# A change to a kernel

A Trainium2 kernel in Tile for eight cores. Each change is traced through the code before it is run; then its result is given, and at the end why.

## The inputs

From the reference program:

~~~python
D_MODEL = 4096
BATCH = 1
SEQ = 256
DEPTH = 1
POOL_WINDOWS = (2, 4, 8, 16)
POOL_GROUPS = 4
POOL_WIDTH = D_MODEL // 2
POOL_GROUP_DIM = POOL_WIDTH // POOL_GROUPS
HEAD_DIM = 128
N_Q_HEADS = D_MODEL // 256
N_KV_HEADS = N_Q_HEADS // 4
GQA_GROUP = N_Q_HEADS // N_KV_HEADS
NSA_WIDTH = N_Q_HEADS * HEAD_DIM
KV_WIDTH = N_KV_HEADS * HEAD_DIM
N_NSA_BRANCHES = 3
CMP_BLOCK = 32
CMP_STRIDE = 16
SLC_BLOCK = 64
SLC_TOPK = 16
WINDOW = 512
Q_BLOCK = 128
N_MERGE = 2
IN_WIDTHS = (POOL_WIDTH, POOL_WIDTH, NSA_WIDTH, NSA_WIDTH, KV_WIDTH, KV_WIDTH, KV_WIDTH, KV_WIDTH, KV_WIDTH, KV_WIDTH, N_NSA_BRANCHES * N_Q_HEADS, N_MERGE * D_MODEL)
IN_WIDTH = 2 * POOL_WIDTH + 2 * NSA_WIDTH + 6 * KV_WIDTH + N_NSA_BRANCHES * N_Q_HEADS + N_MERGE * D_MODEL
EPS = 1e-6
NEG_INF = -1e30
FORCED_SCORE = 1e6
kernel_name = 'hybrid_pool_nsa_gated_trunk'
_drawn_inputs = setup_float32
def setup_float32(seed: int = 0) -> dict:
    key = jax.random.key(0)
    ks = jax.random.split(key, 16)
    def nrm(k, shape, s):
        return jax.random.normal(k, shape, jnp.float32) * s
    return {
        'x': nrm(ks[0], (BATCH, SEQ, D_MODEL), 1.0),
        'norm_g': 1.0 + nrm(ks[1], (DEPTH, D_MODEL), 0.02),
        'w_in': nrm(ks[2], (DEPTH, D_MODEL, IN_WIDTH), D_MODEL ** -0.5),
        'merge_bias': nrm(ks[3], (DEPTH, N_MERGE, D_MODEL), 0.01),
        'pool_w': nrm(ks[4], (DEPTH, POOL_GROUPS, POOL_GROUP_DIM, POOL_GROUP_DIM), POOL_GROUP_DIM ** -0.5),
        'pool_scale': 1.0 + nrm(ks[5], (DEPTH, POOL_WIDTH), 0.1),
        'q_norm_g': 1.0 + nrm(ks[6], (DEPTH, HEAD_DIM), 0.02),
        'k_norm_g': 1.0 + nrm(ks[7], (DEPTH, N_NSA_BRANCHES, HEAD_DIM), 0.02),
        'cmp_pe': nrm(ks[8], (DEPTH, 2, CMP_BLOCK, HEAD_DIM), 0.1),
        'cmp_w1': nrm(ks[9], (DEPTH, 2, CMP_BLOCK * HEAD_DIM, HEAD_DIM), (CMP_BLOCK * HEAD_DIM) ** -0.5),
        'cmp_b1': nrm(ks[10], (DEPTH, 2, HEAD_DIM), 0.01),
        'cmp_w2': nrm(ks[11], (DEPTH, 2, HEAD_DIM, HEAD_DIM), HEAD_DIM ** -0.5),
        'w_pool_up': nrm(ks[12], (DEPTH, POOL_WIDTH, D_MODEL), POOL_WIDTH ** -0.5),
        'w_nsa_up': nrm(ks[13], (DEPTH, NSA_WIDTH, D_MODEL), NSA_WIDTH ** -0.5),
        'w_out': nrm(ks[14], (DEPTH, D_MODEL, D_MODEL), D_MODEL ** -0.5),
    }
def setup_float32(seed=0):
    import zlib
    import numpy as np
    out = dict(_drawn_inputs(seed))
    spreads = {}
    factors = {'norm_g': 6.14,
     'merge_bias': 36.201,
     'q_norm_g': 8.0,
     'k_norm_g': 8.0,
     'cmp_pe': 6.917,
     'cmp_b1': 27.772}
    for name, (base, spread) in spreads.items():
        noise = np.random.default_rng([zlib.crc32(name.encode()), seed]).standard_normal(out[name].shape)
        drawn = base * np.exp(spread * noise) if base else spread * noise
        out[name] = jnp.asarray(drawn.astype(out[name].dtype))
    for name, factor in factors.items():
        out[name] = (out[name] * factor).astype(out[name].dtype)
    return out
def setup_inputs():
    return {k: jnp.asarray(v).astype(jnp.bfloat16) for k, v in setup_float32(0).items()}
~~~

## The kernel

This version passes the check below.

~~~python
from contextlib import ExitStack
import ml_dtypes
import numpy as np
from concourse import bass, mybir
F32 = mybir.dt.float32
F16 = mybir.dt.float16
ENG = mybir.EngineType
BF = mybir.dt.bfloat16
ALU = mybir.AluOpType
ACTF = mybir.ActivationFunctionType
AX = mybir.AxisListType
EPS = 1e-6
NEG = -1e30
T = 256
KT = 32
C_PU, C_PZ, C_Q, C_NZ, C_KV, C_G, C_M = 0, 2048, 4096, 6144, 8192, 11264, 11312
FA, FP = 3, 5
POOLF0 = 4 * FA * 128
def input_shard_spec():
    return {}
def const_tables():
    p = np.arange(128)[:, None]
    f = np.zeros((4, 128, 4 + 2 + 512 + 32 + 128 + 5), np.float32)
    for h in range(4):
        for j in range(4):
            f[h, :, j] = 2.0 ** (-8.0 * (4 * h + j + 1) / 16)
    f[:, :, 4] = (np.arange(128) >= 31)[None]
    f[:, :, 5] = 1.0
    for t in range(2):
        tok = t * 128 + p
        key = np.arange(256)[None]
        f[:, :, 6 + t * 256:6 + (t + 1) * 256] = np.where(key <= tok, key - tok, NEG)
        end = np.arange(15)[None] * 16 + 31
        f[:, :, 518 + t * 16:518 + t * 16 + 15] = np.where(end <= tok, end - tok, NEG)
    f[:, :, 550:678] = np.eye(128)
    for h in range(4):
        for i in range(5):
            f[h, :, 678 + i] = 1.0 if (h * 5 + i) // 4 in (1, 3) else 0.0
    ident = np.eye(128).astype(ml_dtypes.bfloat16)
    a = np.zeros((4, 128, 2, 256), np.float64)
    for g, w in enumerate((2, 4, 8, 16)):
        for t in range(256):
            lo = max(t + 1 - w, 0)
            for s in range(lo, t + 1):
                a[g, s % 128, s // 128, t] += 1.0 / (t + 1 - lo)
            a[g, t % 128, t // 128, t] -= 1.0
    return f, ident, a.reshape(4, 128, 512).astype(ml_dtypes.bfloat16)
def kernel(tc, ins, outs):
    nc = tc.nc
    x = ins["x"][0]
    w_in = ins["w_in"][0]
    w_pu = ins["w_pool_up"][0]
    w_nu = ins["w_nsa_up"][0]
    w_o = ins["w_out"][0]
    out = outs[0][0]
    cf, cid, ca = const_tables()
    cf_d = nc.inline_tensor(cf, name="cf")
    cid_d = nc.inline_tensor(cid, name="cid")
    ca_d = nc.inline_tensor(ca, name="ca")
    with ExitStack() as es:
        P = es.enter_context(tc.sbuf_pool(name="main", bufs=1))
        xgT = P.tile([128, KT, T], BF, name="xgT")
        every = P.tile([128, 8, 4, T], BF, name="every")
        mine = P.tile([128, 4, T], BF, name="mine")
        yk = P.tile([128, 2 * 8 * FP * 128], BF, name="yk")
        yall = [yk[:, i * 5120:(i + 1) * 5120].rearrange("p (s a f) -> p s a f", s=8, a=FP) for i in range(2)]
        kvall = yk[:].bitcast(F16).rearrange("p (s u f) -> p s u f", s=8, u=5)
        kvunit = yk[:].bitcast(F16).rearrange("p (u f) -> p u f", u=40)
        ymine = [P.tile([128, FP, 128], BF, name=f"ymine{i}") for i in range(2)]
        osz = [(0, 0, 512), (1, 0, 256), (1, 256, 256)]
        xo = P.tile([128, 8192], BF, name="xo")
        xall = xo[:].rearrange("p (c t f) -> p c t f", c=8, t=2)
        oall = [xo[:, o * 8:(o + n) * 8].rearrange("p (r f) -> p r f", r=8) for o, n in ((0, 512), (512, 256), (768, 256))]
        omine = [P.tile([128, n], BF, name=f"omine{i}") for i, (_, _, n) in enumerate(osz)]
        kcall = P.tile([128, 8, 16], F16, name="kcall")
        kcmine = P.tile([128, 16], F16, name="kcmine")
        xres = P.tile([128, 2, 512], BF, name="xres")
        gvec = P.tile([32, 128], BF, name="gvec")
        gT = P.tile([128, 32], F32, name="gT")
        vecs = P.tile([128, 128], BF, name="vecs")
        vT = P.tile([128, 128], F32, name="vT")
        ident = P.tile([128, 128], BF, name="ident")
        identf = P.tile([128, 128], F32, name="identf")
        ss = P.tile([128, 2, 8], F32, name="ss")
        rstd = P.tile([128, 2], F32, name="rstd")
        rstd_bc = P.tile([128, T], F32, name="rstd_bc")
        mh = P.tile([128, 2, FP], F32, name="mh")
        th = P.tile([128, 2, FP, T], BF, name="th")
        pg = P.tile([128, FP, 128], F32, name="pg")
        mhalf = P.tile([128, 16], F32, name="mhalf")
        nc.vector.memset(mhalf[:], -0.5)
        nc.vector.memset(kcmine[:], 0.0)
        warm = P.tile([128, 512], BF, name="warm")
        nc.vector.memset(warm[:], 0.0)
        xc = [xall[:, c] for c in range(8)]
        def xload(c):
            nc.sync.dma_start(out=xc[c], in_=x[:, c * 512:(c + 1) * 512].rearrange("(t p) c -> p t c", p=128))
        nc.scalar.dma_start(out=gvec[:], in_=ins["norm_g"][0, :].rearrange("(k p) -> k p", p=128))
        nc.scalar.dma_start(out=ident[:], in_=cid_d[:, :])
        xload(0)
        xload(1)
        with tc.psum_pool(name="warmp", bufs=1) as WP:
            wps = WP.tile([128, 512], F32, name="wps")
            for i in range(9):
                nc.tensor.matmul(wps[:], lhsT=warm[:, 0:128], rhs=warm[:], start=True, stop=True)
        pid = nc.partition_id()
        h = pid // 2
        with tc.collective(replica_groups=[list(range(8))], sems=10,
                           shared_outs=[every[:], kcall[:], yk[:], xo[:]]) as cc:
            s_kc, s_gp, s_kv = cc.sems[0:3]
            s_y = cc.sems[3:5]
            s_o = cc.sems[5:8]
            s_gn = cc.sems[8:10]
            def program(attn):
                nf = FA if attn else FP
                f0 = h * (FA * 128) if attn else h * (FP * 128) + POOLF0
                with ExitStack() as st:
                    S = st.enter_context(tc.sbuf_pool(name="arm", bufs=1))
                    W = st.enter_context(tc.sbuf_pool(name="w", bufs=8))
                    TMP = st.enter_context(tc.sbuf_pool(name="tmp", bufs=2))
                    nmm = 4 if attn else 6
                    MM = st.enter_context(tc.psum_pool(name="mm", bufs=nmm))
                    MS = st.enter_context(tc.psum_pool(name="ms", bufs=8 - nmm))
                    st.enter_context(tc.manual_schedule(engines={ENG.PE, ENG.Activation, ENG.DVE, ENG.SP, ENG.Pool}))
                    def bank():
                        return MM.tile([128, 512], F32, name="mm", tag="mm")
                    def misc(dt=F32):
                        return MS.tile([128, 512 if dt == F32 else 1024], dt, name="ms", tag="ms")
                    def wtile():
                        return W.tile([128, 4096], BF, name="wt", tag="wt")
                    def chunks(n, ncol):
                        m = 4096 // ncol
                        return [(k, min(m, n - k)) for k in range(0, n, m)]
                    def rows(src, r0, nk, c0, ncol):
                        return src[r0:r0 + nk * 128, bass.ds(c0, ncol)].rearrange("(k p) c -> p k c", p=128)
                    def wload(src, r0, c0, ncol, nk):
                        v = wtile()[:, :nk * ncol].rearrange("p (k c) -> p k c", k=nk)
                        nc.sync.dma_start(out=v, in_=rows(src, r0, nk, c0, ncol))
                        return v
                    def fill(gen, n):
                        for _ in range(n):
                            if next(gen, None) is None:
                                return
                    def drain(gen):
                        for _ in gen:
                            pass
                    mb = ins["merge_bias"][0]
                    loads = [(1, ins["q_norm_g"][:, :]), (3, ins["k_norm_g"][0]), (2, ins["cmp_b1"][0])]
                    V_QG, V_KG, V_B1, V_PE, V_SC, V_MB = 0, 1, 4, 6, 38, 42
                    ci = 1 if attn else 0
                    loads += [(32, ins["cmp_pe"][0, ci])]
                    loads += [(4, ins["pool_scale"][0, bass.ds(h * 512, 512)].rearrange("(k p) -> k p", p=128))]
                    for m in range(2):
                        loads += [(nf, mb[m, bass.ds(f0, nf * 128)].rearrange("(k p) -> k p", p=128))]
                    r = 0
                    for n, src in loads:
                        nc.gpsimd.dma_start(out=vecs[r:r + n, :], in_=src)
                        r += n
                    nv = r
                    nc.gpsimd.dma_start(out=identf[:], in_=cf_d[0, :, 550:678])
                    if attn:
                        cst = S.tile([128, 683], F32, name="cst")
                        nc.gpsimd.dma_start(out=cst[:], in_=cf_d[bass.ds(h, 1), :, :].rearrange("o p c -> p (o c)"))
                    else:
                        am = S.tile([128, 2, 256], BF, name="am")
                        nc.gpsimd.dma_start(out=am[:].rearrange("p a b -> p (a b)"), in_=ca_d[bass.ds(h, 1), :, :].rearrange("o p c -> p (o c)"))
                    wc = []
                    c_first = (C_Q if attn else C_PU)
                    for c in range(8):
                        if c > 1:
                            xload(c)
                        if c % 2 == 0:
                            wc.append(wtile()[:].rearrange("p (k c) -> p k c", k=8))
                        nc.sync.dma_start(out=wc[-1][:, (c % 2) * 4:(c % 2) * 4 + 4, :], in_=rows(w_in, c * 512, 4, h * 512 + c_first, 512))
                    psv = misc(BF)
                    nc.tensor.transpose(psv[:, 0:32], gvec[:], ident[0:32, 0:32])
                    nc.vector.tensor_copy(gT[:], psv[:, 0:32])
                    def xtrans(c):
                        ps = misc(BF)
                        for k in range(4):
                            for t in range(2):
                                nc.tensor.transpose(ps[:, k * 256 + t * 128:k * 256 + t * 128 + 128], xc[c][:, t, k * 128:(k + 1) * 128], ident[:])
                        for k in range(4):
                            kt = c * 4 + k
                            if k % 2 == 0:
                                nc.vector.tensor_scalar(out=xgT[:, kt, :], in0=ps[:, k * 256:(k + 1) * 256], scalar1=gT[:, kt:kt + 1], scalar2=None, op0=ALU.mult)
                            else:
                                nc.scalar.activation(xgT[:, kt, :], ps[:, k * 256:(k + 1) * 256], ACTF.Copy, scale=gT[:, kt:kt + 1])
                    def xsq(c):
                        junk = TMP.tile([128, 512], BF, name="junk", tag="junk")
                        nc.scalar.activation(junk[:], xc[c][:, 0, :], ACTF.Square, accum_out=ss[:, 0, c:c + 1])
                        junk2 = TMP.tile([128, 512], BF, name="junk2", tag="junk2")
                        nc.vector.tensor_tensor_reduce(out=junk2[:], in0=xc[c][:, 1, :], in1=xc[c][:, 1, :], scale=1.0, scalar=0.0, op0=ALU.mult, op1=ALU.add, accum_out=ss[:, 1, c:c + 1])
                    def mm_t(acc, wk, kt, nb):
                        for i in range(nb):
                            nc.tensor.matmul(acc[i // 2][:, (i % 2) * 256:(i % 2) * 256 + 256], lhsT=wk[:, i * 128:(i + 1) * 128], rhs=xgT[:, kt, :],
                                             start=(kt == 0 and i % 2 == 0), stop=(kt == 31), skip_group_check=True)
                    def mm_tok(acc, wk, kt, ncol):
                        for t in range(2):
                            nc.tensor.matmul(acc[t][:, 0:ncol], lhsT=xgT[:, kt, t * 128:(t + 1) * 128], rhs=wk[:, 0:ncol], start=(kt == 0), stop=(kt == 31))
                    def half_of(acc, i):
                        return acc[i // 2][:, (i % 2) * 256:(i % 2) * 256 + 256]
                    acc = [misc(), misc()] if attn else [bank(), bank()]
                    xtrans(0)
                    xsq(0)
                    for c in range(8):
                        if c < 7:
                            xtrans(c + 1)
                            xsq(c + 1)
                        if c == 2:
                            psv = misc(BF)
                            nc.tensor.transpose(psv[:, :nv], vecs[:nv, :], ident[:nv, :nv])
                            nc.vector.tensor_copy(vT[:, :nv], psv[:, :nv])
                            nc.vector.tensor_scalar(out=mh[:, :, :nf], in0=vT[:, V_MB:V_MB + 2 * nf].rearrange("p (m f) -> p m f", m=2), scalar1=0.5, scalar2=None, op0=ALU.mult)
                        for k in range(4):
                            kt = c * 4 + k
                            (mm_t if attn else mm_tok)(acc, wc[c // 2][:, kt % 8, :], kt, 4 if attn else 512)
                    def group_t(src, src_c, ncol, post, parts=None):
                        nb = ncol // 128
                        acc = [bank() for _ in range((nb + 1) // 2)]
                        for k0, nk in chunks(32, ncol):
                            if parts is None:
                                wv = wload(src, k0 * 128, src_c, ncol, nk)
                            else:
                                wv = wtile()[:, :nk * ncol].rearrange("p (k c) -> p k c", k=nk)
                                for i, c0 in enumerate(parts):
                                    nc.sync.dma_start(out=wv[:, :, i * 128:(i + 1) * 128], in_=rows(src, k0 * 128, nk, c0, 128))
                            for k in range(nk):
                                mm_t(acc, wv[:, k, :], k0 + k, nb)
                                yield 1
                        for i in range(nb):
                            post(i, half_of(acc, i))
                    sz = S.tile([128, 4, T], F32, name="sz")
                    def post_z(i, ps):
                        zs = TMP.tile([128, T], F32, name="zs", tag="zs")
                        nc.vector.tensor_tensor(zs[:], ps, rstd_bc[:], op=ALU.mult)
                        tz = TMP.tile([128, T], F32, name="tz", tag="tz")
                        nc.scalar.activation(tz[:], zs[:], ACTF.Tanh, scale=0.5)
                        nc.vector.scalar_tensor_tensor(out=sz[:, i, :], in0=tz[:], scalar=1.0, in1=zs[:], op0=ALU.add, op1=ALU.mult)
                    def rstd_calc(zg):
                        s2 = S.tile([128, 2], F32, name="s2")
                        nc.vector.tensor_reduce(out=s2[:], in_=ss[:], axis=AX.X, op=ALU.add)
                        nc.vector.tensor_scalar(out=s2[:], in0=s2[:], scalar1=1.0 / 4096, scalar2=EPS, op0=ALU.mult, op1=ALU.add)
                        nc.gpsimd.tensor_tensor(rstd[:], s2[:], mhalf[:, 0:2], op=ALU.pow)
                        rb = S.tile([128, 2, 128], F32, name="rb")
                        for t in range(2):
                            nc.vector.tensor_copy(rb[:, t, :], rstd[:, t:t + 1].broadcast_to([128, 128]))
                        fill(zg, 12)
                        psr = misc()
                        for t in range(2):
                            nc.tensor.matmul(psr[:, t * 128:(t + 1) * 128], lhsT=rb[:, t, :], rhs=identf[:], start=True, stop=True)
                        nc.vector.tensor_copy(rstd_bc[:], psr[:, 0:256])
                    def mgroups():
                        for m in range(2):
                            def post_m(i, ps, m=m):
                                ms = TMP.tile([128, T], F32, name="ms_", tag="zs")
                                nc.vector.tensor_tensor(ms[:], ps, rstd_bc[:], op=ALU.mult)
                                nc.scalar.activation(th[:, m, i, :], ms[:], ACTF.Tanh, scale=0.5, bias=mh[:, m, i:i + 1])
                            yield from group_t(w_in, C_M + m * 4096 + f0, nf * 128, post_m)
                    def hidden(ckv):
                        Mt = S.tile([128, 32, 16], BF, name="Mt")
                        cv = ckv[:].rearrange("p (n l) -> p l n", l=16)
                        for hf in range(2):
                            nc.vector.tensor_tensor(Mt[:, hf * 16:(hf + 1) * 16, 0:15], cv[:, :, hf:hf + 15],
                                                    vT[:, V_PE + hf * 16:V_PE + hf * 16 + 16].rearrange("p (l o) -> p l o", o=1).broadcast_to([128, 16, 15]), op=ALU.add)
                        return Mt
                    def hidden_mm(Mt, w1):
                        psh = misc()
                        for l in range(32):
                            nc.tensor.matmul(psh[:, 0:15], lhsT=w1[:, l, :], rhs=Mt[:, l, 0:15], start=(l == 0), stop=(l == 31))
                        hs = S.tile([128, 16], F32, name="hs")
                        nc.vector.tensor_scalar(out=hs[:, 0:15], in0=psh[:, 0:15], scalar1=vT[:, V_B1 + ci:V_B1 + ci + 1], scalar2=None, op0=ALU.add)
                        ht = S.tile([128, 16], F32, name="ht")
                        nc.scalar.activation(ht[:, 0:15], hs[:, 0:15], ACTF.Tanh, scale=0.5)
                        nc.vector.tensor_scalar(out=ht[:, 0:15], in0=ht[:, 0:15], scalar1=0.5, scalar2=0.5, op0=ALU.mult, op1=ALU.add)
                        hid = S.tile([128, 16], BF, name="hid")
                        nc.vector.tensor_tensor(hid[:, 0:15], ht[:, 0:15], hs[:, 0:15], op=ALU.mult)
                        return hid
                    def w12():
                        w1 = wtile()[:].rearrange("p (l c) -> p l c", l=32)
                        nc.sync.dma_start(out=w1, in_=ins["cmp_w1"][0, ci].rearrange("(l p) c -> p l c", p=128))
                        w2 = S.tile([128, 128], BF, name="w2")
                        nc.sync.dma_start(out=w2[:], in_=ins["cmp_w2"][0, ci])
                        return w1, w2
                    kg = S.tile([128, 3], F32, name="kg")
                    if attn:
                        qh = S.tile([128, 4, T], BF, name="qh")
                        ql = S.tile([128, 4, T], BF, name="ql")
                        sq = S.tile([128, 4, T], BF, name="sq")
                        akv = [[bank(), bank()], [misc(), misc()]]
                        gt = S.tile([128, 2, 4, 3], F32, name="gt")
                        kvmine = S.tile([128, 5, 2, 128], F16, name="kvmine")
                        def kvgroup():
                            for k0, nk in chunks(32, 652):
                                wv = wtile()[:, :nk * 652].rearrange("p (k c) -> p k c", k=nk)
                                nc.sync.dma_start(out=wv[:, :, 0:640], in_=rows(w_in, k0 * 128, nk, h * 640 + C_KV + 512, 640))
                                nc.sync.dma_start(out=wv[:, :, 640:652], in_=rows(w_in, k0 * 128, nk, h * 12 + C_G, 12))
                                for k in range(nk):
                                    kt = k0 + k
                                    for t in range(2):
                                        for i, (c0, n) in enumerate(((0, 384), (384, 268))):
                                            nc.tensor.matmul(akv[i][t][:, 0:n], lhsT=xgT[:, kt, t * 128:(t + 1) * 128], rhs=wv[:, k, c0:c0 + n], start=(kt == 0), stop=(kt == 31))
                                    yield 1
                        def kvp(u, t):
                            return akv[0][t][:, u * 128:(u + 1) * 128] if u < 3 else akv[1][t][:, (u - 3) * 128:(u - 2) * 128]
                        for j in range(4):
                            a = half_of(acc, j)
                            nc.scalar.activation(sq[:, j, :], a, ACTF.Square)
                            nc.vector.tensor_copy(qh[:, j, :], a)
                            nc.vector.tensor_tensor(ql[:, j, :], a, qh[:, j, :], op=ALU.subtract)
                        kvg = kvgroup()
                        rstd_calc(kvg)
                        nc.vector.tensor_scalar(out=kg[:], in0=vT[:, V_KG:V_KG + 3], scalar1=vT[:, V_QG:V_QG + 1], scalar2=None, op0=ALU.mult)
                        r2 = S.tile([128, 2], F32, name="r2")
                        nc.vector.tensor_tensor(r2[:], rstd[:], rstd[:], op=ALU.mult)
                        rh = S.tile([128, 2], F32, name="rh")
                        nc.vector.tensor_scalar(out=rh[:], in0=rstd[:], scalar1=0.5, scalar2=None, op0=ALU.mult)
                        ones = S.tile([128, 1], BF, name="ones")
                        nc.vector.memset(ones[:], 1.0)
                        psn = misc()
                        for i in range(4):
                            for t in range(2):
                                nc.tensor.matmul(psn[:, i * 2 + t:i * 2 + t + 1], lhsT=sq[:, i, t * 128:(t + 1) * 128], rhs=ones[:], start=True, stop=True)
                        cn = S.tile([128, 4, 2], F32, name="cn")
                        cq = S.tile([128, 4, 2], F32, name="cq")
                        def rms_coef(dst, ssq, tmp, n, mul):
                            nc.vector.tensor_tensor(tmp, ssq, r2[:].rearrange("p (o b) -> p o b", o=1).broadcast_to([128, n, 2]), op=ALU.mult)
                            nc.vector.tensor_scalar(out=tmp, in0=tmp, scalar1=1.0 / 128, scalar2=EPS, op0=ALU.mult, op1=ALU.add)
                            nc.gpsimd.tensor_tensor(dst, tmp, mhalf[:, 0:n * 2].rearrange("p (a b) -> p a b", b=2), op=ALU.pow)
                        rms_coef(cq[:], psn[:, 0:8].rearrange("p (a b) -> p a b", b=2), cn[:], 4, None)
                        nc.vector.tensor_tensor(cq[:], cq[:], rstd[:].rearrange("p (o b) -> p o b", o=1).broadcast_to([128, 4, 2]), op=ALU.mult)
                        nc.vector.tensor_scalar(out=cq[:], in0=cq[:], scalar1=128.0 ** -0.5, scalar2=None, op0=ALU.mult)
                        bias = S.tile([128, 4, 512], F32, name="bias")
                        bc = S.tile([128, 4, 32], F32, name="bc")
                        for j in range(4):
                            nc.gpsimd.tensor_scalar(out=bc[:, j, :], in0=cst[:, 518:550], scalar1=cst[:, j:j + 1], scalar2=None, op0=ALU.mult)
                            nc.gpsimd.tensor_scalar(out=bias[:, j, :], in0=cst[:, 6:518], scalar1=cst[:, j:j + 1], scalar2=None, op0=ALU.mult)
                        drain(kvg)
                        ksq = S.tile([128, 5, 2], F32, name="ksq")
                        for u in range(5):
                            junk = TMP.tile([128, 512], BF, name="junk", tag="junk")
                            nc.scalar.activation(junk[:, 0:128], kvp(u, 0), ACTF.Square, accum_out=ksq[:, u, 0:1])
                            kcp = TMP.tile([128, T], F32, name="kcp", tag="zs")
                            nc.vector.tensor_copy(kcp[:, 0:128], kvp(u, 1))
                            junk2 = TMP.tile([128, 512], BF, name="junk2", tag="junk2")
                            nc.vector.tensor_tensor_reduce(out=junk2[:, 0:128], in0=kcp[:, 0:128], in1=kcp[:, 0:128], scale=1.0, scalar=0.0, op0=ALU.mult, op1=ALU.add, accum_out=ksq[:, u, 1:2])
                        for t in range(2):
                            nc.scalar.activation(gt[:, t, :, :].rearrange("p a b -> p (a b)"), akv[1][t][:, 256:268], ACTF.Tanh, scale=rh[:, t:t + 1])
                        nc.vector.tensor_scalar(out=gt[:], in0=gt[:], scalar1=0.5, scalar2=0.5, op0=ALU.mult, op1=ALU.add)
                        kn = S.tile([128, 5, 2], F32, name="kn")
                        ck = S.tile([128, 5, 2], F32, name="ck")
                        rms_coef(ck[:], ksq[:], kn[:], 5, None)
                        nc.vector.tensor_scalar(out=ck[:], in0=ck[:], scalar1=-1.0, scalar2=None, op0=ALU.add)
                        nc.vector.tensor_tensor(ck[:], ck[:], cst[:, 678:683].rearrange("p (a o) -> p a o", o=1).broadcast_to([128, 5, 2]), op=ALU.mult)
                        for t in range(2):
                            nc.vector.tensor_scalar(out=ck[:, :, t], in0=ck[:, :, t], scalar1=1.0, scalar2=rstd[:, t:t + 1], op0=ALU.add, op1=ALU.mult)
                        for u in range(5):
                            nc.scalar.activation(kvmine[:, u, 0, :], kvp(u, 0), ACTF.Copy, scale=ck[:, u, 0:1])
                            nc.vector.tensor_scalar(out=kvmine[:, u, 1, :], in0=kvp(u, 1), scalar1=ck[:, u, 1:2], scalar2=None, op0=ALU.mult)
                        cc.remote_dma_broadcast_einops(kvall, kvmine[:].rearrange("p u t f -> p u (t f)"), remote_sem=s_kv, repeat="R p u f -> S p R u f")
                        drain(group_t(w_in, h * 512 + C_NZ, 512, post_z))
                        w1, w2 = w12()
                        mg = mgroups()
                        fill(mg, 4)
                        cc.wait_inc(s_kv, 8, acquire=[kvall])
                        cc.wait_inc(s_kc, 8, acquire=[kcall[:]])
                        kcT = S.tile([128, 1, 16], F16, name="kcT")
                        nc.vector.tensor_copy(kcT[:], kcall[:, bass.ds(h * 2 + 1, 1), :])
                        kv = S.tile([128, 5, T], F16, name="kv")
                        for p, e in ((1, 0), (3, 1), (0, 0), (2, 1), (4, 0)):
                            g = h + 4 * p
                            src = kvunit[:, bass.ds(g + (g // 5) * 5, 1), :].rearrange("p o f -> p (o f)")
                            if e == 0:
                                nc.vector.tensor_copy(kv[:, p, :], src)
                            else:
                                nc.scalar.copy(kv[:, p, :], src)
                        identh = S.tile([128, 128], F16, name="identh")
                        nc.vector.tensor_copy(identh[:], ident[:])
                        def qk(ps, j, t, rhs):
                            nc.tensor.matmul(ps, lhsT=qh[:, j, t * 128:(t + 1) * 128], rhs=rhs, start=True, stop=False)
                            nc.tensor.matmul(ps, lhsT=ql[:, j, t * 128:(t + 1) * 128], rhs=rhs, start=False, stop=True)
                        psS = misc()
                        for j in range(4):
                            for t in range(2):
                                o = (j * 2 + t) * 16
                                qk(psS[:, o:o + 15], j, t, kcT[:, 0, 0:15])
                        pkt = misc(F16)
                        for i, p in enumerate((1, 3, 0)):
                            for t in range(2):
                                nc.tensor.transpose(pkt[:, i * 256 + t * 128:i * 256 + t * 128 + 128], kv[:, p, t * 128:(t + 1) * 128], identh[:])
                        kT = S.tile([128, 2, T], F16, name="kT")
                        for i in range(2):
                            nc.vector.tensor_scalar(out=kT[:, i, :], in0=pkt[:, i * 256:(i + 1) * 256], scalar1=kg[:, 1 + i:2 + i], scalar2=None, op0=ALU.mult)
                        cvv = S.tile([128, T], BF, name="cvv")
                        nc.scalar.copy(cvv[:], pkt[:, 512:768])
                        sc = S.tile([128, 4, 2, 16], F32, name="sc")
                        for j in range(4):
                            for t in range(2):
                                o = (j * 2 + t) * 16
                                nc.vector.scalar_tensor_tensor(out=sc[:, j, t, 0:15], in0=psS[:, o:o + 15], scalar=cq[:, j, t:t + 1], in1=bc[:, j, t * 16:t * 16 + 15], op0=ALU.mult, op1=ALU.add)
                        scv = sc[:].rearrange("p j t n -> p (j t) n")[:, :, 0:15]
                        mc = S.tile([128, 8], F32, name="mc")
                        nc.vector.tensor_reduce(out=mc[:], in_=scv, axis=AX.X, op=ALU.max)
                        nc.vector.tensor_tensor(scv, scv, mc[:].rearrange("p (a o) -> p a o", o=1).broadcast_to([128, 8, 15]), op=ALU.subtract)
                        nc.scalar.activation(scv, scv, ACTF.Exp)
                        fill(mg, 6)
                        sbs = {}
                        def stA(j):
                            for t in range(2):
                                K = 128 * (t + 1)
                                ps = misc()
                                v = ps[:, 0:2 * K].rearrange("p (b k) -> p b k", b=2)
                                for b in range(2):
                                    qk(v[:, b, :], j, t, kT[:, b, 0:K])
                                sbs[j, t] = v
                        def stB1(j):
                            for t in range(2):
                                K = 128 * (t + 1)
                                sb = TMP.tile([128, 2, K], F32, name="sb", tag=f"sb{t}")
                                nc.vector.scalar_tensor_tensor(out=sb[:], in0=sbs[j, t], scalar=cq[:, j, t:t + 1],
                                                               in1=bias[:, j:j + 1, t * 256:t * 256 + K].broadcast_to([128, 2, K]), op0=ALU.mult, op1=ALU.add)
                                nm = TMP.tile([128, 2], F32, name="nm", tag=f"nm{t}")
                                nc.vector.tensor_reduce(out=nm[:], in_=sb[:], axis=AX.X, op=ALU.max, negate=True)
                                sums = TMP.tile([128, 2], F32, name="sums", tag=f"sums{t}")
                                for b in range(2):
                                    nc.scalar.activation(sb[:, b, :], sb[:, b, :], ACTF.Exp, bias=nm[:, b:b + 1], accum_out=sums[:, b:b + 1])
                                sbs[j, t] = (sb, sums)
                        def stB2(j):
                            for t in range(2):
                                K = 128 * (t + 1)
                                sb, sums = sbs[j, t]
                                nc.vector.reciprocal(sums[:], sums[:])
                                nc.vector.tensor_tensor(sums[:], sums[:], gt[:, t, j, 1:3], op=ALU.mult)
                                pb = TMP.tile([128, 2, K], BF, name="pb", tag=f"pb{t}")
                                for b in range(2):
                                    nc.vector.tensor_scalar(out=pb[:, b, :], in0=sb[:, b, :], scalar1=sums[:, b:b + 1], scalar2=None, op0=ALU.mult)
                                sbs[j, t] = pb
                        def stC(j):
                            pt = misc(BF)
                            for t in range(2):
                                pb = sbs[j, t]
                                for b in range(2):
                                    for kb_ in range(t + 1):
                                        o = b * 384 + (t * 128 if kb_ == 0 else 256)
                                        nc.tensor.transpose(pt[:, o:o + 128], pb[:, b, kb_ * 128:(kb_ + 1) * 128], ident[:])
                                nc.tensor.transpose(pt[0:15, 768 + t * 128:768 + (t + 1) * 128], pcb[:, j * 2 + t, 0:15], ident[:])
                            ptb = TMP.tile([128, 1024], BF, name="ptb", tag="ptb")
                            nc.scalar.copy(ptb[:, 0:768], pt[:, 0:768])
                            nc.scalar.copy(ptb[0:15, 768:1024], pt[0:15, 768:1024])
                            sbs[j] = ptb
                        def stD(j):
                            ptb = sbs[j]
                            po = misc()
                            nc.tensor.matmul(po[:, 0:256], lhsT=vc[0:15, :], rhs=ptb[0:15, 768:1024], start=True, stop=False)
                            for b in range(2):
                                nc.tensor.matmul(po[:, 0:256], lhsT=kv[:, 2 + 2 * b, 0:128], rhs=ptb[:, b * 384:b * 384 + 256], start=False, stop=False)
                                nc.tensor.matmul(po[:, 128:256], lhsT=kv[:, 2 + 2 * b, 128:256], rhs=ptb[:, b * 384 + 256:b * 384 + 384], start=False, stop=(b == 1))
                            nc.vector.scalar_tensor_tensor(out=mine[:, j, :], in0=po[:, 0:256], scalar=0.5, in1=sz[:, j, :], op0=ALU.mult, op1=ALU.mult)
                        stA(0)
                        stB1(0)
                        Mt = hidden(cvv)
                        fill(mg, 4)
                        sm = S.tile([128, 8], F32, name="sm")
                        nc.vector.tensor_reduce(out=sm[:], in_=scv, axis=AX.X, op=ALU.add)
                        nc.vector.reciprocal(sm[:], sm[:])
                        smv = sm[:].rearrange("p (j t) -> p j t", t=2)
                        for t in range(2):
                            nc.vector.scalar_tensor_tensor(out=smv[:, :, t], in0=smv[:, :, t], scalar=cst[:, 4 + t:5 + t], in1=gt[:, t, :, 0], op0=ALU.mult, op1=ALU.mult)
                        pcb = S.tile([128, 8, 16], BF, name="pcb")
                        nc.vector.tensor_tensor(pcb[:, :, 0:15], scv, sm[:].rearrange("p (a o) -> p a o", o=1).broadcast_to([128, 8, 15]), op=ALU.mult)
                        stB2(0)
                        stA(1)
                        stB1(1)
                        hid = hidden_mm(Mt, w1)
                        fill(mg, 4)
                        psc = misc()
                        nc.tensor.matmul(psc[0:15, 0:128], lhsT=hid[:, 0:15], rhs=w2[:], start=True, stop=True)
                        vc = S.tile([16, 128], BF, name="vc")
                        nc.vector.tensor_copy(vc[0:15, :], psc[0:15, 0:128])
                        for j in range(4):
                            stC(j)
                            if j < 3:
                                stB2(j + 1)
                            if j < 2:
                                stA(j + 2)
                                stB1(j + 2)
                            fill(mg, 5)
                            stD(j)
                            if j % 2 == 1:
                                cc.remote_dma_broadcast_einops(every[:, :, j - 1:j + 1, :], mine[:, j - 1:j + 1, :], remote_sem=s_gn[j // 2], repeat="R p a f -> S p R a f")
                        drain(mg)
                    else:
                        u = S.tile([128, 2, 512], BF, name="u")
                        zg = group_t(w_in, h * 512 + C_PZ, 512, post_z)
                        rstd_calc(zg)
                        nc.vector.tensor_scalar(out=kg[:], in0=vT[:, V_KG:V_KG + 3], scalar1=vT[:, V_QG:V_QG + 1], scalar2=None, op0=ALU.mult)
                        sch = S.tile([128, 4], F32, name="sch")
                        nc.vector.tensor_scalar(out=sch[:], in0=vT[:, V_SC:V_SC + 4], scalar1=0.5, scalar2=None, op0=ALU.mult)
                        for t in range(2):
                            nc.scalar.activation(u[:, t, :], acc[t][:], ACTF.Copy, scale=rstd[:, t:t + 1])
                        drain(zg)
                        ckk = S.tile([128, T], BF, name="ckk")
                        def post_k(i, ps):
                            nc.vector.tensor_tensor(ckk[:], ps, rstd_bc[:], op=ALU.mult)
                        kgp = group_t(w_in, None, 128, post_k, parts=(h * 128 + C_KV,))
                        w1, w2 = w12()
                        pw = S.tile([128, 4, 512], BF, name="pw")
                        nc.sync.dma_start(out=pw[:], in_=ins["pool_w"][0, bass.ds(h, 1), :, :].rearrange("o (k p) c -> p (o k) c", p=128))
                        mT = S.tile([128, 4, T], BF, name="mT")
                        for fb in range(4):
                            ps = misc()
                            nc.tensor.matmul(ps[:, 0:256], lhsT=u[:, 0, fb * 128:(fb + 1) * 128], rhs=am[:, 0, :], start=True, stop=False)
                            nc.tensor.matmul(ps[:, 128:256], lhsT=u[:, 1, fb * 128:(fb + 1) * 128], rhs=am[:, 1, 128:256], start=False, stop=True)
                            nc.vector.tensor_copy(mT[:, fb, :], ps[:, 0:256])
                            fill(kgp, 8)
                        drain(kgp)
                        Mt = hidden(ckk)
                        for ob in range(4):
                            ps = misc()
                            for k in range(4):
                                nc.tensor.matmul(ps[:, 0:256], lhsT=pw[:, k, ob * 128:(ob + 1) * 128], rhs=mT[:, k, :], start=(k == 0), stop=(k == 3))
                            nc.vector.scalar_tensor_tensor(out=mine[:, ob, :], in0=ps[:, 0:256], scalar=sch[:, ob:ob + 1], in1=sz[:, ob, :], op0=ALU.mult, op1=ALU.mult)
                        cc.wait_inc(s_kv, 8, acquire=[kvall])
                        seen = S.tile([128, 4], F16, name="seen")
                        nc.gpsimd.tensor_copy(seen[:], kvall[:, 0::2, 0, 0])
                        cc.remote_dma_broadcast_einops(every[:], mine[:], remote_sem=s_gp, repeat="R p a f -> S p R a f")
                        hid = hidden_mm(Mt, w1)
                        mg = mgroups()
                        fill(mg, 4)
                        psc = misc()
                        nc.tensor.matmul(psc[0:15, 0:128], lhsT=hid[:, 0:15], rhs=w2[:], start=True, stop=True)
                        kcf = S.tile([16, 128], F32, name="kcf")
                        ks2 = S.tile([16, 2], F32, name="ks2")
                        nc.scalar.activation(kcf[0:15, :], psc[0:15, 0:128], ACTF.Square, accum_out=ks2[0:15, 0:1])
                        nc.vector.tensor_scalar(out=ks2[0:15, 0:1], in0=ks2[0:15, 0:1], scalar1=1.0 / 128, scalar2=EPS, op0=ALU.mult, op1=ALU.add)
                        nc.gpsimd.tensor_tensor(ks2[0:15, 1:2], ks2[0:15, 0:1], mhalf[0:15, 0:1], op=ALU.pow)
                        kcb = S.tile([16, 128], F32, name="kcb")
                        nc.vector.tensor_scalar(out=kcb[0:15, :], in0=psc[0:15, 0:128], scalar1=ks2[0:15, 1:2], scalar2=None, op0=ALU.mult)
                        fill(mg, 4)
                        pst = misc()
                        nc.tensor.transpose(pst[:, 0:15], kcb[0:15, :], identf[0:15, 0:15])
                        nc.vector.tensor_scalar(out=kcmine[:, 0:15], in0=pst[:, 0:15], scalar1=kg[:, 0:1], scalar2=None, op0=ALU.mult)
                        cc.remote_dma_broadcast_einops(kcall[:], kcmine[:], remote_sem=s_kc, repeat="R p f -> S p R f")
                        cc.wait_inc(s_kc, 8, acquire=[kcall[:]])
                        drain(mg)
                    upw = []
                    for src in (w_pu, w_nu):
                        for k0, nk in chunks(16, nf * 128):
                            v = wload(src, k0 * 128, f0, nf * 128, nk)
                            upw += [v[:, k, :] for k in range(nk)]
                    wout = [wload(w_o, kc * 1024, pid * 512, 512, 8) for kc in range(4)]
                    nc.sync.dma_start(out=xres[:], in_=x[:, bass.ds(pid * 512, 512)].rearrange("(t p) c -> p t c", p=128))
                    cc.wait_inc(s_gp, 8, acquire=[every[:, 1::2]])
                    for i in range(2):
                        cc.wait_inc(s_gn[i], 8, acquire=[every[:, 0::2, 2 * i:2 * i + 2]])
                    for half in range(2):
                        hs_ = slice(half * 128, half * 128 + 128)
                        bk = [bank() for _ in range(nf)]
                        for b in range(nf):
                            for kt in range(16):
                                nc.tensor.matmul(bk[b][:, 0:128], lhsT=upw[kt][:, b * 128:(b + 1) * 128], rhs=every[:, 2 * (kt // 4) + 1, kt % 4, hs_], start=(kt == 0), stop=(kt == 15))
                            nc.vector.scalar_tensor_tensor(out=pg[:, b, :], in0=th[:, 0, b, hs_], scalar=1.0, in1=bk[b][:, 0:128], op0=ALU.add, op1=ALU.mult)
                        for b in range(nf):
                            for kt in range(16):
                                nc.tensor.matmul(bk[b][:, 128:256], lhsT=upw[16 + kt][:, b * 128:(b + 1) * 128], rhs=every[:, 2 * (kt // 4), kt % 4, hs_], start=(kt == 0), stop=(kt == 15))
                            yt = TMP.tile([128, 128], F32, name="yt", tag="yt")
                            nc.vector.scalar_tensor_tensor(out=yt[:], in0=th[:, 1, b, hs_], scalar=1.0, in1=bk[b][:, 128:256], op0=ALU.add, op1=ALU.mult)
                            nc.vector.tensor_tensor(ymine[half][:, b, :], yt[:], pg[:, b, :], op=ALU.add)
                        cc.remote_dma_broadcast_einops(yall[half][:, :, 0:nf, :], ymine[half][:, 0:nf, :], remote_sem=s_y[half], repeat="R p a f -> S p R a f")
                        cc.wait_inc(s_y[half], 16, acquire=[yall[half]])
                    for oi, (half, c0, ncol) in enumerate(osz):
                        ps = bank()
                        for kt in range(32):
                            if kt < 4 * FA:
                                slot, b = 2 * (kt // FA), kt % FA
                            else:
                                slot, b = 2 * ((kt - 4 * FA) // FP) + 1, (kt - 4 * FA) % FP
                            nc.tensor.matmul(ps[:, 0:ncol], lhsT=yall[half][:, slot, b, :], rhs=wout[kt // 8][:, kt % 8, c0:c0 + ncol], start=(kt == 0), stop=(kt == 31))
                        nc.vector.scalar_tensor_tensor(out=omine[oi][:], in0=ps[:, 0:ncol], scalar=0.5, in1=xres[:, half, c0:c0 + ncol], op0=ALU.mult, op1=ALU.add)
                        cc.remote_dma_broadcast_einops(oall[oi], omine[oi][:], remote_sem=s_o[oi], repeat="R p f -> S p R f")
                        cc.wait_inc(s_o[oi], 16, acquire=[oall[oi]])
            with tc.If(pid % 2 == 0) as cmp:
                program(True)
            with cmp.Else():
                program(False)
        for oi, (half, c0, ncol) in enumerate(osz):
            nc.sync.dma_start(out=out[half * 128:half * 128 + 128, :].rearrange("p (r f) -> p r f", r=8)[:, :, c0:c0 + ncol], in_=oall[oi])
~~~

## The check

Each version is built for the chip and then run in the instruction-level simulator with its race detector on. The run must end, and the outputs must be finite and agree with the reference within bounds. A version can fail by a data race, a semaphore race, a deadlock, NaN or inf, wrong values, a read of memory that it has not written, or a refusal by the build. The simulator fills memory that was never written with NaN and refuses most reads of bytes that still belong to an earlier tile. Tile gives a tile its slot at its first write; tiles of one tag take their slots in the order in which the code first writes them, while other ready work may be reordered; a deadlock over slots is found when the kernel is built. The race detector takes semaphore waits and drains, with what follows from them, as order. Queue order serves between TensorE's matmuls and transposes, except in the row-tile case below; on another engine it does not order a compute instruction's write after an earlier compute instruction's read, whatever the distance. It also counts as data races, when nothing orders them, two engines on one PSUM bank and 32-partition quadrant, reads included; two matmuls from different row tiles of one tiling mode into one bank and quadrant; and two Pool instructions in which different Q7 cores both read or both write the same 16 partitions, the cores being counted from each operand's start partition. A wait on an engine's compute instruction covers its earlier compute instructions. Most reads of SBUF or PSUM bytes last written under another tensor's name are refused, padding included.

## Change 1, to the kernel above

~~~diff
--- before.py
+++ after.py
@@ -207,7 +207,7 @@
                         if c < 7:
                             xtrans(c + 1)
                             xsq(c + 1)
-                        if c == 2:
+                        if c == 6:
                             psv = misc(BF)
                             nc.tensor.transpose(psv[:, :nv], vecs[:nv, :], ident[:nv, :nv])
                             nc.vector.tensor_copy(vT[:, :nv], psv[:, :nv])
@@ -333,8 +333,8 @@
                         bias = S.tile([128, 4, 512], F32, name="bias")
                         bc = S.tile([128, 4, 32], F32, name="bc")
                         for j in range(4):
-                            nc.gpsimd.tensor_scalar(out=bc[:, j, :], in0=cst[:, 518:550], scalar1=cst[:, j:j + 1], scalar2=None, op0=ALU.mult)
-                            nc.gpsimd.tensor_scalar(out=bias[:, j, :], in0=cst[:, 6:518], scalar1=cst[:, j:j + 1], scalar2=None, op0=ALU.mult)
+                            nc.vector.tensor_scalar(out=bc[:, j, :], in0=cst[:, 518:550], scalar1=cst[:, j:j + 1], scalar2=None, op0=ALU.mult)
+                            nc.vector.tensor_scalar(out=bias[:, j, :], in0=cst[:, 6:518], scalar1=cst[:, j:j + 1], scalar2=None, op0=ALU.mult)
                         drain(kvg)
                         ksq = S.tile([128, 5, 2], F32, name="ksq")
                         for u in range(5):
@@ -502,8 +502,27 @@
                         ckk = S.tile([128, T], BF, name="ckk")
                         def post_k(i, ps):
                             nc.vector.tensor_tensor(ckk[:], ps, rstd_bc[:], op=ALU.mult)
-                        kgp = group_t(w_in, None, 128, post_k, parts=(h * 128 + C_KV,))
+                        drain(group_t(w_in, None, 128, post_k, parts=(h * 128 + C_KV,)))
                         w1, w2 = w12()
+                        Mt = hidden(ckk)
+                        mg = mgroups()
+                        fill(mg, 4)
+                        hid = hidden_mm(Mt, w1)
+                        fill(mg, 3)
+                        psc = misc()
+                        nc.tensor.matmul(psc[0:15, 0:128], lhsT=hid[:, 0:15], rhs=w2[:], start=True, stop=True)
+                        kcf = S.tile([16, 128], F32, name="kcf")
+                        ks2 = S.tile([16, 2], F32, name="ks2")
+                        nc.scalar.activation(kcf[0:15, :], psc[0:15, 0:128], ACTF.Square, accum_out=ks2[0:15, 0:1])
+                        nc.vector.tensor_scalar(out=ks2[0:15, 0:1], in0=ks2[0:15, 0:1], scalar1=1.0 / 128, scalar2=EPS, op0=ALU.mult, op1=ALU.add)
+                        nc.gpsimd.tensor_tensor(ks2[0:15, 1:2], ks2[0:15, 0:1], mhalf[0:15, 0:1], op=ALU.pow)
+                        kcb = S.tile([16, 128], F32, name="kcb")
+                        nc.vector.tensor_scalar(out=kcb[0:15, :], in0=psc[0:15, 0:128], scalar1=ks2[0:15, 1:2], scalar2=None, op0=ALU.mult)
+                        fill(mg, 5)
+                        pst = misc()
+                        nc.tensor.transpose(pst[:, 0:15], kcb[0:15, :], identf[0:15, 0:15])
+                        nc.vector.tensor_scalar(out=kcmine[:, 0:15], in0=pst[:, 0:15], scalar1=kg[:, 0:1], scalar2=None, op0=ALU.mult)
+                        cc.remote_dma_broadcast_einops(kcall[:], kcmine[:], remote_sem=s_kc, repeat="R p f -> S p R f")
                         pw = S.tile([128, 4, 512], BF, name="pw")
                         nc.sync.dma_start(out=pw[:], in_=ins["pool_w"][0, bass.ds(h, 1), :, :].rearrange("o (k p) c -> p (o k) c", p=128))
                         mT = S.tile([128, 4, T], BF, name="mT")
@@ -512,9 +531,8 @@
                             nc.tensor.matmul(ps[:, 0:256], lhsT=u[:, 0, fb * 128:(fb + 1) * 128], rhs=am[:, 0, :], start=True, stop=False)
                             nc.tensor.matmul(ps[:, 128:256], lhsT=u[:, 1, fb * 128:(fb + 1) * 128], rhs=am[:, 1, 128:256], start=False, stop=True)
                             nc.vector.tensor_copy(mT[:, fb, :], ps[:, 0:256])
-                            fill(kgp, 8)
-                        drain(kgp)
-                        Mt = hidden(ckk)
+                            fill(mg, 2)
+                        fill(mg, 4)
                         for ob in range(4):
                             ps = misc()
                             for k in range(4):
@@ -524,23 +542,6 @@
                         seen = S.tile([128, 4], F16, name="seen")
                         nc.gpsimd.tensor_copy(seen[:], kvall[:, 0::2, 0, 0])
                         cc.remote_dma_broadcast_einops(every[:], mine[:], remote_sem=s_gp, repeat="R p a f -> S p R a f")
-                        hid = hidden_mm(Mt, w1)
-                        mg = mgroups()
-                        fill(mg, 4)
-                        psc = misc()
-                        nc.tensor.matmul(psc[0:15, 0:128], lhsT=hid[:, 0:15], rhs=w2[:], start=True, stop=True)
-                        kcf = S.tile([16, 128], F32, name="kcf")
-                        ks2 = S.tile([16, 2], F32, name="ks2")
-                        nc.scalar.activation(kcf[0:15, :], psc[0:15, 0:128], ACTF.Square, accum_out=ks2[0:15, 0:1])
-                        nc.vector.tensor_scalar(out=ks2[0:15, 0:1], in0=ks2[0:15, 0:1], scalar1=1.0 / 128, scalar2=EPS, op0=ALU.mult, op1=ALU.add)
-                        nc.gpsimd.tensor_tensor(ks2[0:15, 1:2], ks2[0:15, 0:1], mhalf[0:15, 0:1], op=ALU.pow)
-                        kcb = S.tile([16, 128], F32, name="kcb")
-                        nc.vector.tensor_scalar(out=kcb[0:15, :], in0=psc[0:15, 0:128], scalar1=ks2[0:15, 1:2], scalar2=None, op0=ALU.mult)
-                        fill(mg, 4)
-                        pst = misc()
-                        nc.tensor.transpose(pst[:, 0:15], kcb[0:15, :], identf[0:15, 0:15])
-                        nc.vector.tensor_scalar(out=kcmine[:, 0:15], in0=pst[:, 0:15], scalar1=kg[:, 0:1], scalar2=None, op0=ALU.mult)
-                        cc.remote_dma_broadcast_einops(kcall[:], kcmine[:], remote_sem=s_kc, repeat="R p f -> S p R f")
                         cc.wait_inc(s_kc, 8, acquire=[kcall[:]])
                         drain(mg)
                     upw = []
~~~

### Trace

1. The hunks, in order.
   - `if c == 6:` moves the `vecs` transpose, the `vT` copy and the `mh` scale from trip 2 to trip 6 (tag `ms`, both arms).
   - `bc` and `bias` in the attention arm move from `nc.gpsimd` to `nc.vector`.
   - In the pool arm, `kgp` is drained at once, before `w12()`. `hidden`, `mgroups`, `hidden_mm`, the `kcf`/`ks2`/`kcb` chain and the `kcall` broadcast (`s_kc`) now precede the `pw` load. Fills are 4, 3, 5.
   - In the `mT` loop, `fill(kgp, 8)` becomes `fill(mg, 2)`, with `fill(mg, 4)` after it.
   - The old block after the `every` broadcast goes. `cc.wait_inc(s_kc, 8, ...)` and `drain(mg)` stay.

2. Is `vT` or `mh` read before trip 6? Inside the c loop run only `xtrans` (reads `gT`), `xsq` (writes `ss`) and the two matmul helpers. Outside the moved block, the first `vT` reads are in `kg` and `sch`, after `rstd_calc`; `mh` is first read in `post_m`. All are emitted after the loop, so each read follows its write. The row count is 1+3+2+32+4+2·nf = 48 for attention and 52 for pool, within 128.

3. Does tag `ms` run out at c == 6 in the attention arm? It has 8-4 = 4 slots, and `acc = [misc(), misc()]` holds two from the c = 0 matmuls to the `qh`/`ql` reads. First writes run psv, x0, x1, acc0, acc1, x2, and so on.
   - Trip 2 before: x3, then psv, with the other two slots. Trip 6 now: x7, then psv.
   - psv needs x6's slot. Its readers are the `xgT` copies on DVE and ACT, which wait only for x6's transposes, already earlier on PE. No later PE work is needed, so there is no cycle.
   - In the pool arm `ms` has 2 slots and `acc` sits in `mm`, so the same alternation holds.

4. Are `bc` and `bias` legal on VectorE? Input, output and the `[128, 1]` scalar are float32 in SBUF, all starting at partition 0. The arithmetic is one fp32 multiply; -1e30 times a slope at most 1 is finite. `cst` is written by a DMA from the Pool queue, under that name, before.
   - Readers are the `scalar_tensor_tensor` calls in `sc` and `stB1`, on the same engine. The Trainium skill's VectorE page warns that the pipeline drain alone does not make a same-engine read after write safe. Here the tiles' accesses are tracked and every semaphore comes from Tile; `manual_schedule` fixes order, while the dependency comes from the tile access.
   - Could DVE block? It waits for the `cst` DMA and for `cq`'s Pool `pow`, which itself waits for an earlier DVE write. The `kvg` matmuls need nothing from these instructions. Closed.

5. Does the new pool block read anything not yet written?
   - `ckk` is written by `post_k` at the end of the drain, from `rstd_bc`, ready since `rstd_calc`. `hidden(ckk)` follows.
   - `w1`, `w2` come from `w12()`, before `hidden_mm`. `kg` is written before `sch`. `identf` is loaded at the start. `kcmine` was zeroed whole, so column 15 is written when the broadcast reads 16 columns.
   - `post_m` needs `rstd_bc` and `mh`, both present. `pw` is loaded before the `ob` loop.

6. Weight slots, tag `wt`, 8 of them. Pool first writes: wc 0-3, zg 4-7, kgp 8, w1 9, mg. `chunks(32, 640)` has m = 4096//640 = 6, so 6 tiles per group: 10-15 and 16-21.
   - Tile 8 reuses wc[0], tile 9 wc[1]: read in the loop, released. Tiles 10-15 need wc[2], wc[3] and the zg tiles, all used before. Tile 16 needs the kgp tile, drained. Tile 17 needs w1, whose last reader `hidden_mm` comes before.
   - Fills before `pw`: 4+3+5 = 12 matmul steps, chunks 0 and 1. Then 4×2+4 = 12 more, chunks 2 and 3. 24 is below 32, so the first group does not reach its post until `drain(mg)`. The `pw` DMA stands on SP behind loads of tiles whose slots are free. No cycle.

7. PSUM `mm`, 6 banks in the pool arm. acc takes 2, zg 2, kgp 1. mg group 0 has nb = 5, so 3 banks: the sixth and two of acc's, freed by the `u` activations, which are emitted before `drain(zg)`. Group 1 takes 3 more, from zg and kgp, all read by then. The open group 0 sits in its own banks while other matmuls write `ms` banks, so no `start=True` elsewhere clears its bits.

8. PSUM `ms`, 2 banks. psh, psc, pst, then ps of fb = 0 to 3, then ob.
   - pst needs psh's bank: read by `hs`, which precedes `hid`, which psc's matmul already needs.
   - ps(fb=0) needs psc's bank: read by the ACT Square and by `kcb` on DVE. `kcb` follows through `ks2`, written by ACT, scaled by DVE, raised by Pool, so the two readers of that bank are ordered.
   - ps(fb=1) needs pst's bank, read by the `kcmine` write on DVE. PE waits there, but that write depends only on the earlier transpose. Later trips alternate with `mT` copies. Closed.

9. In-order engines: is there a cycle through Pool? Pool's `pow` on `ks2` stands before the `kcall` broadcast, `seen` and the `every` broadcast. The `pow` waits for DVE, DVE for ACT, ACT for psc on PE, PE for `hid` and the mg loads on SP. None of these waits for Pool work emitted later. Formerly this chain stood behind the `s_kv` wait; now it stands in front, so one cross-core dependency is dropped.

10. Is dropping that dependency harmful? Question: may `kcall` be written remotely before the receiver is ready or has finished with it?
    - `kcall` has one write round and no local access before; readers are the attention `kcT` copy after `cc.wait_inc(s_kc, 8, acquire=[kcall[:]])`, and the pool arm only waits. It is in `shared_outs`, as is `yk`, to which the attention arm broadcasts with no earlier wait on peers' data.
    - `s_kc` gets one broadcast from each of four pool cores and is waited for once per core with 8, the same count that `s_kv` has for four senders and half the 16 that `s_y` has for eight. An early arrival before the `s_kv` wait is on another semaphore.

11. The reuse of `yk` by `yall`: does the pool core still tell others that kv landed? `cc.wait_inc(s_kv, ...)`, then `seen`, then the `every` broadcast remain in that order. Senders of `yall` first wait for `s_gp` and `s_gn`. An attention core sends `s_gn` after its `kv` copies: `s_gn[1]` follows `stD(3)`, whose matmuls read `kv`. The moved `kcall` broadcast is not part of this chain.
    - Deadlock across cores: attention's kv send needs no peer's data. Pool's kc send now needs no peer's data either. Attention waits for both, then sends; pool waits for kv, then sends. Acyclic.

12. Space: no new tile name, tag or shape. Numbers: the same operations in the same precision; only order and one engine change.

13. Weighed: nothing found fails. The riskiest new access is the early remote write to `kcall`, closed by the single `cc.wait_inc(s_kc, 8, acquire=[kcall[:]])` before its only reader and by its having no earlier use. Second is the slot order of `ms` in the pool arm, closed by step 8. The forecast is a pass, with residual doubt on the collective's unseen internals.

Verdict before the run: it passes the check (chance of passing: 88 in 100).

### Result

The version failed with a data race.

~~~text
concourse.bass_interp.WorkerRaceCondition: Worker process crashed during simulation: 2 (exit code 1), 4 (exit code 1), 6 (exit code 1), 8 (exit code 1)
Worker 2 raised bass_rust.RaceCondition: Multi-core race on yk_100: prior op issued by core 1, current op issued by core 0 (detected on core 1)
WRITE(yk_100) without proper synchronization with prior op READ(yk_100) which is core 1 Pool instruction #17, but this WRITE is only synchronized with core 1 Pool instructions through #16.
Prior Instruction I-2529 :  PL TensorCopy wait:S[collective_2_88]>=8 out=[dt.float16@seen_2528_set:[[4, 128], [1, 4]]] in=[dt.float16@yk_100_set:[[10240, 128], [2560, 4]]]  update:S[Pool_88]++1 layer=timed_kernel
Current Instruction I-1596 :  PL RemoteDMABroadcastHostgenTriggerAnt wait:S[DVE_88]>=184 out=[dt.bfloat16@yk_100_set:[[10240, 128], [640, 8], [1, 384]]] in=[dt.bfloat16@ymine0_101_set:[[640, 128], [1, 384]]] contiguous_bytes=768 remote_sem=104 remote_sem_name=collective_3_88 local_sem_update=SyncUpdate(sync_type='semaphore', id=117, ant_name='DMAHOSTGEN0_88', update_mode='sem-add-imm', update_value=16, update_reg=None) src_stride_d=0 src_stride_i=262144 src_stride_j=0 dst_stride_s=1280 dst_stride_i=262144 dst_stride_j=0 dim_i=128 dim_j=1 dst_shared=False cce=0 cce_dtype=0 replica_group_size=8  [cut]
Prior Instruction Traceback:
File "kernel.py", line 586, in kernel
program(False)
File "kernel.py", line 543, in program
nc.gpsimd.tensor_copy(seen[:], kvall[:, 0::2, 0, 0])
Current Instruction Traceback:
File "kernel.py", line 584, in kernel
program(True)
File "kernel.py", line 570, in program
cc.remote_dma_broadcast_einops(yall[half][:, :, 0:nf, :], ymine[hal
~~~

## Trying a fix

Core 0's `yall` broadcast writes core 1's `yk` unordered after core 1's `seen` read, Pool #17; only Pool through #16 is covered. Pool issues the `every` broadcast after `seen`, but queue order does not complete that read, and the broadcast's source `mine` comes from DVE. Formerly the `ks2` `pow` stood after `seen`; DVE waited for it in `kcb`, then `kcmine`, `s_kc` and `kcT` carried the order to the attention cores, and `s_gn` to all senders. The change moves that `pow` ahead of `seen`, so the chain ends one instruction short. One repair is to complete the read before core 1 signals. Reading on DVE before `mine` is written does so: the broadcast's DVE wait covers the read, whichever core writes `yk`, and the `kcall` chain stays moved.

~~~diff
--- before.py
+++ after.py
@@ -534,4 +534,7 @@
                             fill(mg, 2)
                         fill(mg, 4)
+                        cc.wait_inc(s_kv, 8, acquire=[kvall])
+                        seen = S.tile([128, 4], F16, name="seen")
+                        nc.vector.tensor_copy(seen[:], kvall[:, 0::2, 0, 0])
                         for ob in range(4):
                             ps = misc()
@@ -539,7 +542,4 @@
                                 nc.tensor.matmul(ps[:, 0:256], lhsT=pw[:, k, ob * 128:(ob + 1) * 128], rhs=mT[:, k, :], start=(k == 0), stop=(k == 3))
                             nc.vector.scalar_tensor_tensor(out=mine[:, ob, :], in0=ps[:, 0:256], scalar=sch[:, ob:ob + 1], in1=sz[:, ob, :], op0=ALU.mult, op1=ALU.mult)
-                        cc.wait_inc(s_kv, 8, acquire=[kvall])
-                        seen = S.tile([128, 4], F16, name="seen")
-                        nc.gpsimd.tensor_copy(seen[:], kvall[:, 0::2, 0, 0])
                         cc.remote_dma_broadcast_einops(every[:], mine[:], remote_sem=s_gp, repeat="R p a f -> S p R a f")
                         cc.wait_inc(s_kc, 8, acquire=[kcall[:]])
~~~

The `s_gp` send waits for the last DVE write of `mine`, hence for `seen` and the eight `s_kv` counts, so every `yall` sender is ordered after both. DVE now blocks on `s_kv` before the `ob` loop, and PE may wait for an `ms` bank. The attention cores send kv without any peer's data, and `kcall` is sent earlier, so no cycle forms. Space is unchanged. A second race hidden behind this one is the remaining doubt. Chance of passing: 88 in 100.

The patched version passed the check.

The run confirms that the patched version passes the check; it was not run on a chip. The patch cures the race: `seen` now precedes every write of `mine` on DVE, so the send's DVE wait covers it. It gives up an overlap, since all four writes of `mine` now stand behind the kv arrival, where `seen` just before the `ob == 3` write would hold back one. The change's earlier `kcall` block stays.

## Why change 1 failed

The check's text decides: waits and drains order, while Pool queue order does not order a write after an earlier read. Before the change, the wait for a later Pool result covered the read.

On a chip only the checker objects: nothing uses `seen`, and the Pool queue is strict FIFO by the Trainium skill's PSUM page, so the trigger still follows `seen`'s wait for `s_kv` (not run).

The trace in hindsight. Step 11 went wrong. It asked the right question about `yk`, then closed it because `seen` and the `every` broadcast "remain in that order". That takes issue order on Pool for completion, which the check's text denies outside TensorE. It also declared that "The moved `kcall` broadcast is not part of this chain", when it was the only carrier.

The printed code shows this before any run: nothing reads `seen`, and the `every` broadcast reads `mine`, written only by DVE.

Step 9 saw that the chain moved from behind the `s_kv` wait to in front, but step 10 tested only `kcall` for harm. Step 9's `s_kv` wait is real, because `seen` itself waits for that count on Pool. Step 10, with "the pool arm only waits", treats `cc.wait_inc` as something the core executes: it only declares a count, and the pool arm's `s_kc` declaration has no reader of `kcall` after it there, so that count is waited for only at the kernel's end.

To carry over. When a block with a Pool instruction moves ahead of a Pool read of a shared buffer that peers overwrite, find which later wait covers that read's completion; a broadcast standing behind it on the Pool queue does not cover it for the race detector.
